# A change to a kernel

A Trainium2 kernel in Tile for eight cores. Each change is traced through the code before it is run; then its result is given, and at the end why.

## The inputs

From the reference program:

~~~python
D_MODEL = 1024
BATCH = 1
SEQ = 1024
DEPTH = 2
DEC_BATCH = 1
DEC_SEQ = 2048
PAST_LEN = 128
N_EVEN = (DEPTH + 1) // 2
N_ODD = DEPTH // 2
EPS = 1e-6
F32 = jnp.float32
S5_WIDTH = D_MODEL // 2
S5_GROUP = 16
S5_GROUPS = S5_WIDTH // S5_GROUP
S5_STATE = 64
DT_MIN = 1e-3
DT_MAX = 1e-1
RW_WIDTH = D_MODEL // 2
RW_HEAD = 64
RW_HEADS = RW_WIDTH // RW_HEAD
RW_LORA_W = 64
RW_LORA_A = 64
RW_LN_EPS = 64e-5
RW_SHIFTED = 3 * RW_WIDTH + RW_LORA_W + RW_LORA_A
EVEN_IN = 2 * S5_WIDTH + RW_SHIFTED + RW_WIDTH
EVEN_MIX = S5_WIDTH + RW_WIDTH
AT_HEADS = 16
AT_KV_HEADS = 4
AT_GROUP = AT_HEADS // AT_KV_HEADS
AT_HEAD_DIM = D_MODEL // AT_HEADS
AT_WINDOW = 128
AT_BLOCK = 128
AT_WIDTH = AT_HEADS * AT_HEAD_DIM
AT_KV_WIDTH = AT_KV_HEADS * AT_HEAD_DIM
ODD_IN = 2 * AT_WIDTH + 2 * AT_KV_WIDTH
NEG_INF = -1e30
kernel_name = "hybrid_s5_rwkv7_swa_encoder"
~~~

## The kernel

This version passes the check below. Parts that the changes do not touch are left out, as marked.

~~~python
import math
import ml_dtypes
import numpy as np
import concourse.bass as bass
import concourse.tile as tile
from concourse import mybir
F16 = mybir.dt.float16
BF = mybir.dt.bfloat16
F32 = mybir.dt.float32
AF = mybir.ActivationFunctionType
OP = mybir.AluOpType
AX = mybir.AxisListType
RG = [list(range(8))]
# ... lines 14 to 37 left out
def _host_consts():
    c = {}
    ii = np.arange(128)
    pos, blk = ii % 64, ii // 64
    same = blk[:, None] == blk[None, :]
    s, t = pos[:, None], pos[None, :]
    c["ident"] = np.eye(128, dtype=np.float16)
    cm = [(s < t), (s <= t), (s > t), (s >= t)]
    c["cum"] = np.stack([np.where(same, m - 0.5, 0.0) for m in cm], 1).astype(np.float16)
    c["half"] = np.where(blk[:, None] == np.arange(2)[None], 0.5, 0.0).astype(np.float16)
# ... lines 48 to 55 left out
    nm = np.zeros((128, 6, 2, 64), np.float32)
    r = sp
    for l, b in enumerate((1, 2, 4, 8, 16, 32)):
# ... lines 59 to 61 left out
        nm[:, l, 0] = -1.0 * up
        nm[:, l, 1] = -1.0 * lo
    c["nmask"] = nm.astype(np.float16)
    c["eye8"] = np.tile((sp == q).astype(np.float16)[:, None, :], (1, 8, 1))
# ... lines 66 to 83 left out
    nd = np.where(np.abs(rel) <= 128, -np.abs(rel), -1e30).astype(np.float32)
    al = np.tile(nd[None, :, None, :], (8, 1, 3, 1))
    al[0, :, 0, :128] = -1e30
    al[7, :, 0, 256:] = -1e30
    al[0, :, 1, :128] = -1e30
    al[7, :, 2, 256:] = -1e30
    c["nd"] = al.astype(ml_dtypes.bfloat16)
    sl = 2.0 ** (-8.0 * np.arange(1, 17) / 16)
    c["isl"] = np.tile((1 / sl)[None], (128, 1)).astype(np.float32)
    return c
SLOPES = [float(np.exp2(np.float32(-8.0 * h / 16))) for h in range(1, 17)]
def kernel(tc, ins, outs):
    nc = tc.nc
    pid = nc.partition_id()
    PE, V, S, G, Y = nc.tensor, nc.vector, nc.scalar, nc.gpsimd, nc.sync
    hc = _host_consts()
# ... lines 100 to 119 stand in the diff
                    if e[0] > 0:
# ... lines 121 to 127 stand in the diff
            t = pc.tile(list(a.shape), dt, name="c_" + name)
            idx = tuple(slice(None) for _ in a.shape)
            (eng or Y).dma_start(out=t[idx], in_=d[idx])
            return t
        ident = const("ident")
        pa = tc.sbuf_pool(name="pa", bufs=1, side="right")
        esA = ExitStack()
        pa = esA.enter_context(pa)
        KR = pa.tile([16, 63, 4, 16], F16, name="KR")
        WB = pa.tile([128, 2, 4, 32, 16], F16, name="WB")
        x = pa.tile([128, 3, 1024], BF, name="x")
        S.dma_start(out=x[:, 0], in_=ins["x_prompt"][0])
        S.dma_start(out=x[:, 1:3], in_=ins["x_sample"][0].rearrange("(j p) d -> p j d", p=128))
        pw = es.enter_context(tc.sbuf_pool(name="pw", bufs=2))
        esX = ExitStack()
        px = esX.enter_context(tc.sbuf_pool(name="px", bufs=1))
        gB = pa.tile([128, 1024], BF, name="gB")
        S.dma_start(out=gB[:], in_=ins["ev_norm"][0].partition_broadcast(128))
        p5 = esX.enter_context(tc.sbuf_pool(name="p5", bufs=1))
# ... lines 147 to 152 left out
        V.tensor_copy(identb[:], ident[:])
        def s5_setup():
# ... lines 155 to 157 left out
            Y.dma_start(out=kt[:], in_=nc.inline_tensor(hc["kt"], name="hc_kt")[:, :])
            sm = T([128, 2, 96], name="sm")
            Y.dma_start(out=sm[:], in_=nc.inline_tensor(hc["sm"], name="hc_sm")[:, :, :])
            e16 = T([16, 4, 16], name="e16")
            Y.dma_start(out=e16[:], in_=nc.inline_tensor(hc["eye16"], name="hc_e16")[:, :, :])
            ld = T([128, 4], BF, name="ld")
            for d in range(2):
                Y.dma_start(out=ld[d * 64:d * 64 + 64], in_=ins["s5_log_dt"][0, d].partition_broadcast(64))
# ... lines 166 to 168 left out
            for j, n in enumerate(("re", "im")):
                Y.dma_start(out=ar0[:, j], in_=ins["s5_a_" + n][0].rearrange("d g n -> g d n"))
                Y.dma_start(out=cr0[:, j], in_=ins["s5_c_" + n][0].rearrange("d g c n -> (g c) d n"))
                for d in range(2):
                    Y.dma_start(out=br0[d * 64:d * 64 + 64, j], in_=ins["s5_b_" + n][0, d].rearrange("g n c -> n g c"))
            db = T([16, 4, 16], BF, name="db")
            Y.dma_start(out=db[:], in_=ins["s5_d"][0].rearrange("(g c) -> g c", c=16).partition_broadcast(16))
            yield
# ... lines 177 to 179 left out
            for j in range(2):
                tp = pcb.tile([128, 128], BF, name="cb")
                PE.transpose(tp[:, 0:4], ar0[:, j].rearrange("g d n -> g (d n)"), identb[0:4, 0:4])
                PE.transpose(tp[:, 64:128], cr0[:, j].rearrange("g d n -> g (d n)"), identb[0:64, 0:64])
                V.tensor_copy(A[:, j], tp[:, 0:4])
                V.tensor_copy(C[:, j].rearrange("p g c -> p (g c)"), tp[:, 64:128])
            V.tensor_copy(B[:], br0[:])
            dt = T([128, 4], name="dt")
            S.activation(dt[:], ld[:], AF.Exp)
# ... lines 189 to 198 left out
            th = T([128, 2, 4], name="th5")
# ... lines 200 to 284 left out
            for ri in range(2):
                for gh in range(2):
                    tp = pcb.tile([128, 2, 4, 128], F16, name="cb")
# ... lines 288 to 298 left out
                    b = pcb.tile([16, 32, 16], F32, name="cb")
# ... lines 300 to 312 left out
        S.dma_start(out=wC[:], in_=W[:, :, 2560:2688])
# ... lines 314 to 316 left out
        for n, (dst, hf, off) in enumerate(((wA, 0, 1024), (wA, 1, 1536), (wB, 0, 0), (wB, 1, 2048))):
# ... lines 318 to 332 left out
        eye8 = const("eye8")
# ... lines 334 to 338 left out
        Y.dma_start(out=mu[0:64, 0:1], in_=mrow[bass.ds(pid * 64, 64)].unsqueeze(1))
        Y.dma_start(out=mu[64:128, 0:1], in_=mrow[bass.ds(pid * 64 + 512, 64)].unsqueeze(1))
        Y.dma_start(out=mu[64:128, 1:2], in_=mrow[bass.ds(pid * 64 + 1024, 64)].unsqueeze(1))
        Y.dma_start(out=mu[:, 2:3], in_=mrow[1536:1664].unsqueeze(1))
# ... lines 343 to 355 left out
        Y.dma_start(out=wlb[64:128, 128:192], in_=ins["rw_a_up"][0])
        V.tensor_copy(wl[:], wlb[:])
        bl = pc.tile([1, 192], BF, name="bl")
        for d in range(2):
            Y.dma_start(out=bl[0:1, d * 64:(d + 1) * 64], in_=ins["rw_w0"][0, d].unsqueeze(0))
        Y.dma_start(out=bl[0:1, 128:192], in_=ins["rw_a0"][0].unsqueeze(0))
# ... lines 362 to 364 left out
        for j, n in enumerate(["rw_k_k", "rw_k_a", "rw_ln_g", "rw_ln_b"]):
            Y.dma_start(out=chb[:, j], in_=ins[n][0].partition_broadcast(128))
        Y.dma_start(out=chb[:, 4], in_=ins["rw_r_k"][0, 0].partition_broadcast(128))
        chp = pc.tile([128, 6, 64], F16, name="chp")
        V.tensor_copy(chp[:, 0:5], chb[:])
        V.tensor_scalar(chp[:, 5], chb[:, 1], -1.0, 1.0, OP.mult, OP.add)
        def chv(j, n=4):
            return chp[:, j:j + 1, :].to_broadcast([128, n, 64])
        zs = pc.tile([128, 3, 2, 512], F16, name="zs")
# ... lines 374 to 376 left out
        G.memset(epsr[:], -0.5)
# ... lines 378 to 382 left out
        def rms(xin, gb, hTt, pool, sqj, ss, rs, tiles=(0, 1, 2)):
            for i in tiles:
                S.activation(sqj[:], xin[:, i], AF.Square, accum_out=ss[:, i:i + 1])
                G.tensor_scalar(ss[:, i:i + 1], ss[:, i:i + 1], 1.0 / 1024, 1e-6, OP.mult, OP.add)
                G.tensor_tensor(rs[:, i:i + 1], ss[:, i:i + 1], epsr[:, i:i + 1], OP.pow)
                xn = pool.tile([128, 1024], F16, name="xn")
                V.scalar_tensor_tensor(xn[:], xin[:, i], rs[:, i:i + 1], gb[:], OP.mult, OP.mult)
                tp = bank([128, 8, 128], F16)
                for k in range(8):
                    PE.transpose(tp[:, k], xn[:, k * 128:(k + 1) * 128], ident[:])
                S.copy(hTt[:, 0:4, i * 128:(i + 1) * 128], tp[:, 0:4])
                V.tensor_copy(hTt[:, 4:8, i * 128:(i + 1) * 128], tp[:, 4:8])
        rms(x, gB, hT, pw, sqj, ss, rs)
        def proj(dst, lhs, eng):
            pb = bank([128, 384])
            for k in range(8):
                PE.matmul(pb[:], lhsT=lhs(k), rhs=hT[:, k], start=(k == 0), stop=(k == 7))
            (S.copy if eng else V.tensor_copy)(dst, pb[:])
        proj(srcC[:], lambda k: wC[:, k], 0)
        for _ in s5s:
            pass
        def two(w, k, h):
            return w[:, k, h].rearrange("p a n -> p (a n)")
        for h in range(8):
            proj(srcA[:, h], lambda k: two(wA, k, h), h % 2)
        for h in range(8):
            proj(srcB[:, h], lambda k: two(wB, k, h), h % 2)
        LEN = [1024, 2048]
        PADL = 16
        bufs = [[px.tile([128, PADL + n + PADL], F16, name="xb%s%d" % (b, i)) for i, n in enumerate(LEN)] for b in "ABC"]
        for b in range(3):
            for i, n in enumerate(LEN):
                G.memset(bufs[b][i][:, 0:PADL], 0.0)
                G.memset(bufs[b][i][:, PADL + n:], 0.0)
        def inner(b, i):
# ... lines 418 to 425 stand in the diff
                    inc += cc.remote_dma_broadcast_einops(inner(b, i).rearrange("p (r f) -> p r f", r=8), sr[:, :, sl[i]], remote_sem=cc.sems[i], rearrange="R p S f -> S p R f")
                cc.wait_inc(cc.sems[i], inc, acquire=[inner(b, i) for b in range(3)])
        for i in range(3):
            for j in range(2):
                pb = bank([128, 512])
                for k in range(8):
                    PE.matmul(pb[:], lhsT=hT[:, k, i * 128:(i + 1) * 128], rhs=wZ[j][:, k], start=(k == 0), stop=(k == 7))
                th = pw.tile([128, 512], F32, name="zth")
                S.activation(th[:], pb[:], AF.Tanh, scale=0.5)
                V.tensor_scalar(th[:], th[:], 0.5, 0.5, OP.mult, OP.add)
                V.tensor_tensor(zs[:, i, j], pb[:], th[:], OP.mult)
        esA.close()
        pg = es.enter_context(tc.sbuf_pool(name="pg", bufs=1, side="right", reuse_waits="tile"))
        wglu = pg.tile([128, 4, 512], BF, name="wglu")
        Y.dma_start(out=wglu[:], in_=ins["s5_glu_w"][0].rearrange("(c p) n -> p c n", p=128))
        bglu = pg.tile([1, 512], BF, name="bglu")
        Y.dma_start(out=bglu[:], in_=ins["s5_glu_b"][0].unsqueeze(0))
        yar = pg.tile([128, 3, 8, 64], F16, name="yar")
        ybr = pg.tile([128, 3, 8, 64], F16, name="ybr")
        esR = ExitStack()
        pr = esR.enter_context(tc.sbuf_pool(name="pr", bufs=1, reuse_waits="tile"))
        pt = esR.enter_context(tc.sbuf_pool(name="pt", bufs=2, reuse_waits="tile"))
# ... lines 448 to 454 left out
        YB = pr.tile([128, 24, 64], F16, name="YB")
# ... lines 456 to 461 left out
        def group(seq, t0):
            base = 0 if seq == 0 else 8
            g0 = base + t0
            c0 = 2 * g0
# ... lines 466 to 469 left out
            cp = bank([128, 512])
            for j, w in enumerate((0, -1, 1)):
# ... lines 472 to 474 left out
            S.copy(twla[64:128], cp[64:128])
            yield
            rk = pt.tile([128, 4, 2, 64], F16, name="rk")
            uv = pt.tile([128, 4, 2, 64], F16, name="uv")
            for b, dst in ((0, rk), (1, uv)):
                pb = bank([128, 4, 2, 64])
                for tl in range(4):
                    for j, w in enumerate((0, -1, 1)):
                        PE.matmul(pb[:, tl], lhsT=win(b, tl, w), rhs=dg[:, b, min(j, 1)], start=(j == 0), stop=(j == 2))
                S.copy(dst[:], pb[:])
                yield
            r, k, v = rk[:, :, 0], rk[:, :, 1], uv[:, :, 1]
            sa = pt.tile([128, 4, 192], F16, name="sa")
            for hf in range(2):
# ... lines 489 to 493 left out
                th = pt.tile([128, 2, 192], F32, name="lth", bufs=1)
# ... lines 495 to 519 left out
            st = pt.tile([128, 4, 4], F32, name="st")
# ... lines 521 to 533 left out
            V.tensor_reduce(st[:, 2], rr[:], AX.X, OP.add)
            V.tensor_tensor(BV[:, g0:g0 + 4], v, st[:, 2].unsqueeze(2).to_broadcast([128, 4, 64]), OP.mult)
            yield
            AM = pt.tile([128, 4, 2, 2, 64], BF, name="AM")
            ro = pt.tile([128, 4, 2, 64], BF, name="ro")
            be = pt.tile([128, 4, 2, 64], BF, name="be")
            ka = pt.tile([128, 4, 2, 64], BF, name="ka")
            def bc(q):
                return q.unsqueeze(2).to_broadcast([128, 4, 2, 64])
# ... lines 543 to 549 left out
            yield
            FT = pt.tile([128, 4, 4, 128], BF, name="FT")
            for hf in range(2):
                tp = bank([128, 2, 4, 128], BF)
                for tl in range(2):
                    q = hf * 2 + tl
                    for j, sr in enumerate((be, ka, al, ro)):
                        PE.transpose(tp[:, tl, j], sr[:, q].rearrange("p d n -> p (d n)"), identb[:])
                S.copy(FT[:, hf * 2:hf * 2 + 2], tp[:])
            yield
            GT = pt.tile([128, 2, 4, 2, 2, 64], BF, name="GT")
            for hf in range(2):
                for d in range(2):
                    gb = bank([128, 2, 2, 2, 64])
                    dr = slice(d * 64, d * 64 + 64)
                    for tl in range(2):
                        q = hf * 2 + tl
                        for p in range(2):
                            pp = slice(p * 64, p * 64 + 64)
                            for j in range(2):
                                PE.matmul(gb[pp, tl, j], lhsT=FT[dr, q, j, pp], rhs=FT[dr, q, 2:4, pp], start=True, stop=True)
                    V.tensor_tensor(GT[:, d, hf * 2:hf * 2 + 2].rearrange("p a b c n -> p (a b) (c n)"),
                                    gb[:].rearrange("p a b c n -> p (a b) (c n)"),
                                    gmask[:, d].rearrange("p c n -> p (c n)").unsqueeze(1).to_broadcast([128, 4, 128]), OP.mult)
            yield
            def nmb(l):
                return nmask[:, l].unsqueeze(1).to_broadcast([128, 4, 2, 64])
            X = pt.tile([128, 4, 2, 64], F16, name="X", tag="X", bufs=3)
            Yt = pt.tile([128, 4, 2, 64], F16, name="Yt", tag="Yt", bufs=3)
            t3 = pt.tile([128, 4, 2, 64], F16, name="t3", tag="Pn")
            V.tensor_tensor(t3[:].rearrange("p q d n -> p d q n"), GT[:, :, :, 0, 0], nmask[:, 0].unsqueeze(2).to_broadcast([128, 2, 4, 64]), OP.mult)
            V.tensor_tensor(Yt[:].rearrange("p a b n -> p (a b) n"), t3[:].rearrange("p a b n -> p (a b) n"), eye8[:], OP.add)
            V.transpose(X[:].rearrange("p a b n -> p (a b n)"), Yt[:].rearrange("p a b n -> p (a b n)"))
            yield
            def level_op(l):
                A_ = pt.tile([128, 2, 4, 64], BF, name="lvl", bufs=4)
                V.tensor_tensor(A_[:], GT[:, :, :, 0, 0], nmask[:, l].unsqueeze(2).to_broadcast([128, 2, 4, 64]), OP.mult)
                return A_
            nxt = level_op(1)
            quad = [(q, d, slice(p * 64, p * 64 + 64)) for q in range(4) for d in range(2) for p in range(2)]
            for l in range(1, 6):
                pp = bank([128, 4, 2, 64])
                A_ = nxt
                if l < 5:
                    nxt = level_op(l + 1)
                for q, d, p in quad:
# ... lines 596 to 602 stand in the diff
                    PE.matmul(xp[:], lhsT=ident[:], rhs=X[:], start=True, stop=False, skip_group_check=True)
                    for n, (q, d, p) in enumerate(quad):
                        PE.matmul(xp[p, q, d], lhsT=Yt[p, q, d], rhs=Pn[p, q, d], start=False, stop=(n == 15), skip_group_check=True)
                    X2 = pt.tile([128, 4, 2, 64], F16, name="X", tag="X", bufs=3)
                    S.copy(X2[:], xp[:])
                yp = bank([128, 4, 2, 64])
                PE.matmul(yp[:], lhsT=ident[:], rhs=Yt[:], start=True, stop=False, skip_group_check=True)
                for n, (q, d, p) in enumerate(quad):
                    PE.matmul(yp[p, q, d], lhsT=Pn[p, q, d], rhs=Yt[p, q, d], start=False, stop=(n == 15), skip_group_check=True)
                Y2 = pt.tile([128, 4, 2, 64], F16, name="Yt", tag="Yt", bufs=3)
                S.copy(Y2[:], yp[:])
                X, Yt = X2, Y2
                yield
            mv = bank([128, 4, 2, 64])
            for q, d, p in quad:
                PE.matmul(mv[p, q, d], lhsT=GT[p, d, q, 1, 0], rhs=v[p, q], start=True, stop=True)
            S.copy(AM[:, :, :, 1], mv[:])
            yield
            nWU = pt.tile([128, 4, 2, 2, 64], BF, name="nWU")
            for hf in range(2):
                zp = bank([128, 2, 2, 2, 64])
# ... lines 624 to 630 left out
            yield
            for p in range(2):
                pp = slice(p * 64, p * 64 + 64)
                mq = bank([128, 4, 2, 64])
                PE.matmul(mq[:, :, 0], lhsT=ident[:], rhs=eye8[:, 0:4], start=True, stop=False, skip_group_check=True)
                PE.matmul(mq[:, :, 1], lhsT=identb[:], rhs=FT[:, :, 3, pp], start=False, stop=False, skip_group_check=True)
                for q in range(4):
                    for d in range(2):
                        dr = slice(d * 64, d * 64 + 64)
                        PE.matmul(mq[dr, q, 0], lhsT=nWU[pp, q, d, 0], rhs=be[pp, q, d], start=False, stop=False, skip_group_check=True)
                        PE.matmul(mq[dr, q, 1], lhsT=nWU[pp, q, d, 0], rhs=GT[pp, d, q, 0, 1], start=False, stop=(q == 3 and d == 1), skip_group_check=True)
                emv = EM[:, c0 + p:c0 + 8:2]
                V.tensor_tensor(MQ[:, c0 + p:c0 + 8:2].rearrange("p q a n -> p q (a n)"), mq[:].rearrange("p q a n -> p q (a n)"),
                                emv.unsqueeze(2).to_broadcast([128, 4, 128]), OP.mult)
                ncp = bank([128, 4, 64])
                for q in range(4):
                    for d in range(2):
                        dr = slice(d * 64, d * 64 + 64)
                        PE.matmul(ncp[dr, q], lhsT=ka[pp, q, d], rhs=v[pp, q], start=True, stop=False)
                        PE.matmul(ncp[dr, q], lhsT=be[pp, q, d], rhs=nWU[pp, q, d, 1], start=False, stop=True)
                V.tensor_tensor(NCt[:, c0 + p:c0 + 8:2], ncp[:], emv.unsqueeze(2).to_broadcast([128, 4, 64]), OP.mult)
                yield
            yl = bank([128, 4, 64])
            for q in range(4):
                for p in range(2):
                    pp = slice(p * 64, p * 64 + 64)
# ... lines 657 to 659 left out
            S.copy(YL[:, g0:g0 + 4], yl[:])
# ... lines 661 to 663 left out
            V.memset(SST[64:128, lo + n - 1], 0.0)
        def chain(seq, steps):
            lo, n = (0, 16) if seq == 0 else (16, 32)
            for i in steps:
                if i >= n - 1:
                    continue
                while (seq, i // 8) not in done or (seq, (n - 1 - i) // 8) not in done:
                    yield
                cb = pcb.tile([128, 2, 64], F32, name="cb")
                for d, (c, nx) in enumerate(((lo + i, lo + i + 1), (lo + n - 1 - i, lo + n - 2 - i))):
                    dr = slice(d * 64, d * 64 + 64)
                    PE.matmul(cb[dr, d], lhsT=MQ[dr, c, 0], rhs=SST[dr, c], start=True, stop=True)
                    V.scalar_tensor_tensor(SST[dr, nx], cb[dr, d], EM[dr, c:c + 1], NCt[dr, c], OP.mult, OP.add)
                if i % 2:
# ... lines 678 to 684 stand in the diff
                    PE.matmul(yp[p * 64:p * 64 + 64, q], lhsT=MQ[:, c, 1], rhs=SST[:, c], start=True, stop=True)
            y = pt.tile([128, n, 64], F32, name="yf", tag="EA", bufs=1)
            sq = pt.tile([128, n, 64], F32, name="ysq", tag="ER", bufs=1)
            yield
            s1 = pt.tile([128, n], F32, name="s1")
            s2 = pt.tile([128, n], F32, name="s2")
            V.tensor_tensor(y[:], yp[:], YL[:, g0:g0 + n], OP.add)
            V.tensor_reduce(s1[:], y[:], AX.X, OP.add)
            V.tensor_scalar(s1[:], s1[:], 1.0 / 64, None, OP.mult)
            V.tensor_tensor(y[:], y[:], s1[:].unsqueeze(2).to_broadcast([128, n, 64]), OP.subtract)
            yield
            S.activation(sq[:], y[:], AF.Square)
            V.tensor_reduce(s2[:], sq[:], AX.X, OP.add)
            G.tensor_scalar(s2[:], s2[:], 1.0 / 64, 64e-5, OP.mult, OP.add)
            G.tensor_tensor(s2[:], s2[:], phalf[:, 0:n], OP.pow)
            yield
            V.tensor_tensor(y[:], y[:], s2[:].unsqueeze(2).to_broadcast([128, n, 64]), OP.mult)
            G.tensor_tensor(y[:], y[:], chv(2, n), OP.mult)
            G.tensor_tensor(y[:], y[:], chv(3, n), OP.add)
            V.tensor_tensor(YB[:, g0:g0 + n], y[:], BV[:, g0:g0 + n], OP.add)
# ... lines 705 to 708 left out
        def s5_main():
            for g in range(4):
                ub = bank([128, 384])
                for sq in range(2):
# ... lines 713 to 717 left out
                    S.copy(UU[:, g, :, sq * 32:sq * 32 + J], o.rearrange("p (a j) -> p a j", a=4))
                yield
            st = []
            for ri in range(2):
                b = bank([128, 4, 96])
# ... lines 723 to 726 left out
                S.copy(t[:], b[:])
                st.append(t)
                yield
            sr, si = st
            T = [pw.tile([128, 4, 96], F32, name="s5w%d" % i, tag=("zth", "xn")[i % 2]) for i in range(4)]
            G.tensor_tensor(T[0][:], sr[:], ROT[:, 0], OP.mult)
            G.tensor_tensor(T[1][:], si[:], ROT[:, 1], OP.mult)
            G.tensor_tensor(T[0][:], T[0][:], T[1][:], OP.add)
            G.tensor_tensor(T[2][:], si[:], ROT[:, 0], OP.mult)
            G.tensor_tensor(T[3][:], sr[:], ROT[:, 1], OP.mult)
            G.tensor_tensor(T[2][:], T[2][:], T[3][:], OP.subtract)
            yield
# ... lines 739 to 741 left out
            for src, dst in ((T[0], sr), (T[2], si)):
                for h, rev in ((slice(0, 64), 0), (slice(64, 128), 1)):
                    V.tensor_tensor_scan(fl(dst, h, rev), fl(DEC, h, rev), fl(src, h, rev), 0.0, OP.mult, OP.add)
            G.tensor_tensor(T[0][:], sr[:], ROT[:, 2], OP.mult)
            G.tensor_tensor(T[1][:], si[:], ROT[:, 3], OP.mult)
            G.tensor_tensor(T[2][:], si[:], ROT[:, 2], OP.mult)
            G.tensor_tensor(T[3][:], sr[:], ROT[:, 3], OP.mult)
            yield
            V.memset(HIN[0:64, :, :, 0], 0.0)
            V.memset(HIN[64:128, :, :, 95], 0.0)
            for h, o, i in ((slice(0, 64), slice(1, 96), slice(0, 95)), (slice(64, 128), slice(0, 95), slice(1, 96))):
                V.tensor_tensor(HIN[h, 0, :, o], T[0][h, :, i], T[1][h, :, i], OP.subtract)
                V.tensor_tensor(HIN[h, 1, :, o], T[2][h, :, i], T[3][h, :, i], OP.add)
            yield
            for g in range(4):
                b = bank([96, 512])
# ... lines 758 to 761 left out
                (S.copy if g % 2 else V.tensor_copy)(YA0[:, g], b[:])
                yield
            S.activation(YAg[:].rearrange("p t (g c) -> p g t c", g=4), YA0[:].rearrange("p g (t c) -> p g t c", c=16), AF.Gelu_apprx_tanh)
        def s5_send():
            yield from s5_main()
            YAd = nc.dram_tensor("ya_scr", [3072, 64], F16)
            Y.dma_start(out=YAd[:, :].rearrange("(j t) c -> j (t c)", t=32), in_=YAg[:].rearrange("p t c -> p (t c)"))
            with tc.collective(replica_groups=RG, shared_outs=[yar[:]], sems=1) as cc:
                inc = cc.remote_dma_broadcast_einops(yar[:, 0], YAd[0:1024].rearrange("(s t) c -> t s c", t=128), remote_sem=cc.sems[0], rearrange="R t S c -> S t R c")
                for j in range(2):
                    inc += cc.remote_dma_broadcast_einops(yar[:, 1 + j], YAd[1024:3072].rearrange("(s j t) c -> j t s c", j=2, t=128)[j], remote_sem=cc.sems[0], rearrange="R t S c -> S t R c")
                cc.wait_inc(cc.sems[0], inc, acquire=[yar[:]])
        chain_init(0)
        chain_init(1)
        done = set()
        def lane(gs):
            for g in gs:
                yield from group(*g)
                done.add((g[0], g[1] // 4))
        def post(seq, first, n):
            yield from chain(seq, range(first, n))
            for q in range(n // 16):
# ... lines 784 to 795 stand in the diff
        esR.close()
# ... lines 797 to 843 stand in the diff
            PE.matmul(gb[:], lhsT=ones[:], rhs=bglu[:], start=False, stop=True)
            th = pw.tile([128, 512], F32, name="zth")
# ... lines 846 to 875 stand in the diff
                PE.matmul(b[:], lhsT=h2T[:, k, i * 128:(i + 1) * 128], rhs=w2[off][:, k], start=(k == 0), stop=(k == 7))
            return b
        def head_rstd(src, n, extra):
            sq = p2.tile([128, n, 64], F32, name="hsq%d" % n)
# ... lines 880 to 991 stand in the diff
~~~

## The check

Each version is built for the chip and then run in the instruction-level simulator with its race detector on. The run must end, and the outputs must be finite and agree with the reference within bounds. A version can fail by a data race, a semaphore race, a deadlock, NaN or inf, wrong values, a read of memory that it has not written, or a refusal by the build. The simulator fills memory that was never written with NaN and refuses most reads of bytes that still belong to an earlier tile. Tile gives a tile its slot at its first write; tiles of one tag take their slots in the order in which the code first writes them, while other ready work may be reordered; a deadlock over slots is found when the kernel is built. The race detector takes semaphore waits and drains, with what follows from them, as order. Queue order serves between TensorE's matmuls and transposes, except in the row-tile case below; on another engine it does not order a compute instruction's write after an earlier compute instruction's read, whatever the distance. It also counts as data races, when nothing orders them, two engines on one PSUM bank and 32-partition quadrant, reads included; two matmuls from different row tiles of one tiling mode into one bank and quadrant; and two Pool instructions in which different Q7 cores both read or both write the same 16 partitions, the cores being counted from each operand's start partition. A wait on an engine's compute instruction covers its earlier compute instructions. Most reads of SBUF or PSUM bytes last written under another tensor's name are refused, padding included.

## Change 1, to the kernel above

~~~diff
--- before.py
+++ after.py
@@ -100,20 +100,12 @@
     from contextlib import ExitStack
     es = ExitStack()
     with es:
-        ps = es.enter_context(tc.psum_pool(name="ps", bufs=5))
+        ps = es.enter_context(tc.psum_pool(name="ps", bufs=6))
         pcb = es.enter_context(tc.psum_pool(name="pcb", bufs=2))
         pc = es.enter_context(tc.sbuf_pool(name="pc", bufs=1))
         def bank(shape, dt=F32):
             return ps.tile(shape, dt, name="bk")
-        pdm = es.enter_context(tc.psum_pool(name="pdm", bufs=1))
-        warm = pdm.tile([128, 512], F32, name="warm")
-        def heat(n):
-            for _ in range(n):
-                PE.matmul(warm[:], lhsT=ident[:], rhs=eye8[:], start=True, stop=True)
-        def heatx(t, n):
-            for _ in range(n):
-                PE.matmul(warm[:], lhsT=ident[:], rhs=t[:], start=True, stop=True)
-        def run(streams, hot=0):
+        def run(streams):
             live = [[off, g] for off, g in streams]
             while live:
                 for e in list(live):
@@ -121,7 +113,6 @@
                         e[0] -= 1
                     elif next(e[1], "end") == "end":
                         live.remove(e)
-                heat(hot)
         def const(name, dt=F16, eng=None):
             a = hc[name]
             d = nc.inline_tensor(a, name="hc_" + name)
@@ -418,8 +409,7 @@
             return bufs[b][i][:, PADL:PADL + LEN[i]]
         sl = [slice(0, 128), slice(128, 384)]
         with tc.collective(replica_groups=RG, shared_outs=[inner(b, i) for b in range(3) for i in range(2)], sems=2) as cc:
-            for i in range(2):
-                n = [128, 256][i]
+            for i in (1, 0):
                 inc = 0
                 inc += cc.remote_dma_broadcast_einops(inner(2, i).rearrange("p (r f) -> p r f", r=8), srcC[:, sl[i]], remote_sem=cc.sems[i], repeat="R p f -> S p R f")
                 for b, sr in ((0, srcA), (1, srcB)):
@@ -596,7 +586,6 @@
                     PE.matmul(pp[p, q, d], lhsT=A_[p, d, q], rhs=X[p, q, d], start=True, stop=True)
                 Pn = pt.tile([128, 4, 2, 64], F16, name="Pn")
                 V.tensor_copy(Pn[:], pp[:])
-                heatx(X, 0)
                 yield
                 if l < 5:
                     xp = bank([128, 4, 2, 64])
@@ -678,7 +667,7 @@
                     yield
         def final(g0, n=8):
             yield
-            yp = bank([128, n, 64])
+            yp = pcb.tile([128, n, 64], F32, name="cb") if g0 == 0 else bank([128, n, 64])
             for q in range(n):
                 for p in range(2):
                     c = 2 * (g0 + q) + p
@@ -784,12 +773,12 @@
                 yield from final((0 if seq == 0 else 8) + 8 * q)
         run([(0, lane([(1, 0), (1, 4), (0, 0)])), (8, lane([(1, 12), (1, 8), (0, 4)])), (12, s5_send()), (0, post(1, 0, 32)), (0, post(0, 0, 16))])
         with tc.collective(replica_groups=RG, shared_outs=[ybr[:]], sems=2) as cc:
-            inc = cc.remote_dma_broadcast_einops(ybr[:, 0], YB[:, 0:8], remote_sem=cc.sems[0], rearrange="R t S c -> S t R c")
-            cc.wait_inc(cc.sems[0], inc, acquire=[ybr[:, 0]])
             inc = 0
             for j in range(2):
                 inc += cc.remote_dma_broadcast_einops(ybr[:, 1 + j], YB[:, 8 + j:24:2], remote_sem=cc.sems[1], rearrange="R t S c -> S t R c")
             cc.wait_inc(cc.sems[1], inc, acquire=[ybr[:, 1:3]])
+            inc = cc.remote_dma_broadcast_einops(ybr[:, 0], YB[:, 0:8], remote_sem=cc.sems[0], rearrange="R t S c -> S t R c")
+            cc.wait_inc(cc.sems[0], inc, acquire=[ybr[:, 0]])
         if DBG:
             DBG.dump("YB", YB[:])
             DBG.dump("YAg", YAg[:])
@@ -797,47 +786,60 @@
         esX.close()
         pd = es.enter_context(tc.sbuf_pool(name="pd", bufs=1, reuse_waits="tile"))
         p2 = es.enter_context(tc.sbuf_pool(name="p2", bufs=2, reuse_waits="tile"))
+        ORD = (1, 2, 0)
+        W2 = ins["od_w_in"][0].rearrange("(c p) n -> p c n", p=128)
         wo1 = pd.tile([128, 8, 1024], BF, name="wo1")
         Y.dma_start(out=wo1[:], in_=ins["ev_w_out"][0].rearrange("(c p) n -> p c n", p=128))
-        W2 = ins["od_w_in"][0].rearrange("(c p) n -> p c n", p=128)
+        x2 = [pd.tile([128, 1024], BF, name="x2_%d" % i, tag="xz%d" % i) for i in range(3)]
+        for i in ORD:
+            Y.dma_start(out=x2[i][:], in_=ins["x_prompt"][0] if i == 0 else ins["x_sample"][0, (i - 1) * 128:i * 128])
+        x1 = pd.tile([128, 3, 1024], F32, name="x1")
+        g2 = pd.tile([128, 1024], BF, name="g2")
+        Y.dma_start(out=g2[:], in_=ins["od_norm"][0].partition_broadcast(128))
+        mix = [pd.tile([128, 2, 512], F16, name="mix%d" % i, tag="mq%d" % i) for i in range(3)]
+        qT, sz = {}, {}
+        h2T = pd.tile([128, 8, 384], F16, name="h2T")
         w2 = {1024: pd.tile([128, 8, 512], BF, name="w2k")}
         w2q = pd.tile([128, 8, 1024], BF, name="w2q")
         w2z = pd.tile([128, 8, 1024], BF, name="w2z")
         for j in range(2):
             w2[j * 512] = w2q[:, :, j * 512:(j + 1) * 512]
             w2[1536 + j * 512] = w2z[:, :, j * 512:(j + 1) * 512]
-        for n, (a, b) in enumerate(((1024, 1536), (0, 512), (512, 1024), (1536, 2048), (2048, 2560))):
-            Y.dma_start(out=w2[a][:, :, :], in_=W2[:, :, a:b])
-        wo2 = pd.tile([128, 8, 1024], BF, name="wo2")
-        Y.dma_start(out=wo2[:], in_=ins["od_w_out"][0].rearrange("(c p) n -> p c n", p=128))
-        g2 = pd.tile([128, 1024], BF, name="g2")
-        Y.dma_start(out=g2[:], in_=ins["od_norm"][0].partition_broadcast(128))
         qkb = pd.tile([128, 2, 64], BF, name="qkb")
         Y.dma_start(out=qkb[:, 0], in_=ins["at_q_norm"][0].partition_broadcast(128))
         Y.dma_start(out=qkb[:, 1], in_=ins["at_k_norm"][0].partition_broadcast(128))
         skb = pd.tile([128, 16], BF, name="skb")
         Y.dma_start(out=skb[:], in_=ins["at_sink"][0].partition_broadcast(128))
+        isl = pd.tile([128, 16], F32, name="isl")
+        Y.dma_start(out=isl[:], in_=nc.inline_tensor(hc["isl"], name="hc_isl")[:, :])
+        for a, b in ((1024, 1536), (0, 512), (512, 1024), (1536, 2048), (2048, 2560)):
+            Y.dma_start(out=w2[a][:, :, :], in_=W2[:, :, a:b])
         nd = pd.tile([128, 3, 384], BF, name="nd")
         Y.dma_start(out=nd[:], in_=nc.inline_tensor(hc["nd"], name="hc_nd")[bass.ds(pid, 1)].rearrange("o p i k -> p (o i) k"))
-        isl = pd.tile([128, 16], F32, name="isl")
-        Y.dma_start(out=isl[:], in_=nc.inline_tensor(hc["isl"], name="hc_isl")[:, :])
-        x2 = pd.tile([128, 3, 1024], BF, name="x2")
-        Y.dma_start(out=x2[:, 0], in_=ins["x_prompt"][0])
-        Y.dma_start(out=x2[:, 1:3], in_=ins["x_sample"][0].rearrange("(j p) d -> p j d", p=128))
+        wo2 = pd.tile([128, 8, 1024], BF, name="wo2")
+        Y.dma_start(out=wo2[:], in_=ins["od_w_out"][0].rearrange("(c p) n -> p c n", p=128))
         gk = pd.tile([128, 64], F32, name="gk")
         V.tensor_tensor(gk[:], qkb[:, 0], qkb[:, 1], OP.mult)
         V.tensor_scalar(gk[:], gk[:], 0.125, None, OP.mult)
         sink = pd.tile([128, 16], F32, name="sink")
         V.tensor_copy(sink[:], skb[:])
-        x1 = pd.tile([128, 3, 1024], F32, name="x1")
-        mix = pd.tile([128, 3, 2, 512], F16, name="mix", tag="qT")
-        for i in range(3):
+        phalf2 = pd.tile([128, 8], F32, name="phalf2")
+        G.memset(phalf2[:], -0.5)
+        ss2 = pd.tile([128, 3], F32, name="ss2")
+        rs2 = pd.tile([128, 3], F32, name="rs2")
+        kv = pd.tile([128, 3, 2, 256], F16, name="kv")
+        kvd = [nc.dram_tensor("kvall%d" % n, [8, 128, (512, 1024)[n]], F16) for n in range(2)]
+        nb = pd.tile([128, 4, 2, 256], F16, name="nb")
+        kT = pd.tile([128, 4, 7, 128], F16, name="kT")
+        yo = pd.tile([128, 3, 1024], BF, name="yo")
+        def glu(i):
             yaf = yar[:, i].rearrange("p r c -> p (r c)")
             tp = bank([128, 4, 128], F16)
             for k in range(4):
                 PE.transpose(tp[:, k], yaf[:, k * 128:(k + 1) * 128], ident[:])
             yaT = p2.tile([128, 4, 128], F16, name="yaT")
             S.copy(yaT[:], tp[:])
+            yield
             gb = bank([128, 512])
             for k in range(4):
                 PE.matmul(gb[:], lhsT=yaT[:, k], rhs=wglu[:, k], start=(k == 0), stop=False)
@@ -846,30 +848,8 @@
             S.activation(th[:], gb[:], AF.Tanh, scale=0.5)
             V.tensor_scalar(th[:], th[:], 0.5, 0.5, OP.mult, OP.add)
             V.tensor_tensor(th[:], th[:], yaf, OP.mult)
-            V.tensor_tensor(mix[:, i, 0], th[:], zs[:, i, 0], OP.mult)
-        h2T = pd.tile([128, 8, 384], F16, name="h2T")
-        ss2 = pd.tile([128, 3], F32, name="ss2")
-        rs2 = pd.tile([128, 3], F32, name="rs2")
-        for i in range(3):
-            V.tensor_tensor(mix[:, i, 1], ybr[:, i].rearrange("p r c -> p (r c)"), zs[:, i, 1], OP.mult)
-            tp = bank([128, 8, 128], F16)
-            mf = mix[:, i].rearrange("p a n -> p (a n)")
-            for k in range(8):
-                PE.transpose(tp[:, k], mf[:, k * 128:(k + 1) * 128], ident[:])
-            mT = p2.tile([128, 8, 128], F16, name="mT")
-            S.copy(mT[:, 0:4], tp[:, 0:4])
-            V.tensor_copy(mT[:, 4:8], tp[:, 4:8])
-            for j in range(2):
-                ob = bank([128, 512])
-                for k in range(8):
-                    PE.matmul(ob[:], lhsT=mT[:, k], rhs=wo1[:, k, j * 512:(j + 1) * 512], start=(k == 0), stop=(k == 7))
-                V.tensor_tensor(x1[:, i, j * 512:(j + 1) * 512], ob[:], x2[:, i, j * 512:(j + 1) * 512], OP.add)
-            sqj2 = pw.tile([128, 1024], F16, name="sqj2", tag="zth")
-            rms(x1, g2, h2T, pw, sqj2, ss2, rs2, (i,))
-        qT = pd.tile([128, 3, 8, 128], F16, name="qT")
-        kv = pd.tile([128, 3, 2, 256], F16, name="kv")
-        kvall = nc.dram_tensor("kvall", [8, 128, 1536], F16)
-        sz = pd.tile([128, 3, 1024], F16, name="sz", tag="x2")
+            V.tensor_tensor(mix[i][:, 0], th[:], zs[:, i, 0], OP.mult)
+            yield
         def p2m(i, off):
             b = bank([128, 512])
             for k in range(8):
@@ -880,112 +860,166 @@
             S.activation(sq[:], src, AF.Square)
             r = p2.tile([128, n], F32, name="hr%d" % n)
             V.tensor_reduce(r[:], sq[:], AX.X, OP.add)
-            G.tensor_scalar(r[:], r[:], 1.0 / 64, 1e-6, OP.mult, OP.add)
+            V.tensor_scalar(r[:], r[:], 1.0 / 64, 1e-6, OP.mult, OP.add)
             G.tensor_tensor(r[:], r[:], phalf2[:, 0:n], OP.pow)
             if extra is not None:
-                G.tensor_tensor(r[:], r[:], extra, OP.mult)
+                V.tensor_tensor(r[:], r[:], extra, OP.mult)
             return r[:].unsqueeze(2).to_broadcast([128, n, 64])
-        phalf2 = pd.tile([128, 8], F32, name="phalf2")
-        G.memset(phalf2[:], -0.5)
-        for i in range(3):
+        def outproj(i):
+            V.tensor_tensor(mix[i][:, 1], ybr[:, i].rearrange("p r c -> p (r c)"), zs[:, i, 1], OP.mult)
+            tp = bank([128, 8, 128], F16)
+            mf = mix[i][:].rearrange("p a n -> p (a n)")
+            for k in range(8):
+                PE.transpose(tp[:, k], mf[:, k * 128:(k + 1) * 128], ident[:])
+            mT = p2.tile([128, 8, 128], F16, name="mT")
+            S.copy(mT[:, 0:4], tp[:, 0:4])
+            V.tensor_copy(mT[:, 4:8], tp[:, 4:8])
+            yield
+            for j in range(2):
+                ob = bank([128, 512])
+                for k in range(8):
+                    PE.matmul(ob[:], lhsT=mT[:, k], rhs=wo1[:, k, j * 512:(j + 1) * 512], start=(k == 0), stop=(k == 7))
+                V.tensor_tensor(x1[:, i, j * 512:(j + 1) * 512], ob[:], x2[i][:, j * 512:(j + 1) * 512], OP.add)
+                yield
+            sqj2 = pw.tile([128, 1024], F16, name="sqj2", tag="zth")
+            rms(x1, g2, h2T, pw, sqj2, ss2, rs2, (i,))
+            yield
             b = p2m(i, 1024)
             kview = b[:, 0:256].rearrange("p (h n) -> p h n", n=64)
+            S.copy(kv[:, i, 1], b[:, 256:512])
             r = head_rstd(kview, 4, None)
             kf = p2.tile([128, 4, 64], F32, name="kf")
             V.tensor_tensor(kf[:], kview, r, OP.mult)
             V.tensor_tensor(kv[:, i, 0].rearrange("p (h n) -> p h n", n=64), kf[:], gk[:].unsqueeze(1).to_broadcast([128, 4, 64]), OP.mult)
-            S.copy(kv[:, i, 1], b[:, 256:512])
-        with tc.collective(replica_groups=RG, shared_outs=[kvall[:, :, :]], sems=1) as cc:
-            inc = cc.remote_dma_broadcast_einops(kvall[:, :, :].rearrange("r p n -> p r n"), kv[:].rearrange("p i a n -> p (i a n)"), remote_sem=cc.sems[0], repeat="R p f -> S p R f")
-            cc.wait_inc(cc.sems[0], inc, acquire=[kvall[:, :, :]])
-        for i in range(3):
+            yield
+        def kvsend(n):
+            src = kv[:, 0] if n == 0 else kv[:, 1:3]
+            src = src.rearrange("p a n -> p (a n)") if n == 0 else src.rearrange("p i a n -> p (i a n)")
+            dst = kvd[n][:, :, :]
+            with tc.collective(replica_groups=RG, shared_outs=[dst], sems=1) as cc:
+                inc = cc.remote_dma_broadcast_einops(dst.rearrange("r p n -> p r n"), src, remote_sem=cc.sems[0], repeat="R p f -> S p R f")
+                cc.wait_inc(cc.sems[0], inc, acquire=[dst])
+            lft, rgt = (pid + 7) % 8, (pid + 1) % 8
+            for m, who, t in (((0, lft, 0), (1, rgt, 0)) if n == 0 else ((2, lft, 1), (3, rgt, 0))):
+                Y.dma_start(out=nb[:, m].rearrange("p a n -> p (a n)"), in_=kvd[n][bass.ds(who, 1), :, t * 512:(t + 1) * 512].rearrange("o p n -> p (o n)"))
+        blocks = [nb[:, 0], kv[:, 0], nb[:, 1], nb[:, 2], kv[:, 1], kv[:, 2], nb[:, 3]]
+        def qz(i):
+            qT[i] = pd.tile([128, 8, 128], F16, name="qT%d" % i, tag="mq%d" % i)
             for j in range(2):
                 b = p2m(i, j * 512)
                 qv = b[:].rearrange("p (h n) -> p h n", n=64)
                 r = head_rstd(qv, 8, isl[:, j * 8:j * 8 + 8])
+                yield
                 qn = p2.tile([128, 8, 64], F16, name="qn")
                 V.tensor_tensor(qn[:], qv, r, OP.mult)
+                yield
                 tp = bank([128, 4, 128], F16)
                 for k in range(4):
                     PE.transpose(tp[:, k], qn[:, 2 * k:2 * k + 2].rearrange("p h n -> p (h n)"), ident[:])
-                S.copy(qT[:, i, j * 4:j * 4 + 4], tp[:])
+                S.copy(qT[i][:, j * 4:j * 4 + 4], tp[:])
+                yield
+        def zz(i):
+            sz[i] = pd.tile([128, 1024], F16, name="sz%d" % i, tag="xz%d" % i)
             for j in range(2):
                 b = p2m(i, 1536 + j * 512)
                 th = pw.tile([128, 512], F32, name="zth")
                 S.activation(th[:], b[:], AF.Tanh, scale=0.5)
                 V.tensor_scalar(th[:], th[:], 0.5, 0.5, OP.mult, OP.add)
-                V.tensor_tensor(sz[:, i, j * 512:(j + 1) * 512], b[:], th[:], OP.mult)
-        nb = pd.tile([128, 4, 2, 256], F16, name="nb")
-        lft, rgt = (pid + 7) % 8, (pid + 1) % 8
-        for n, (who, t) in enumerate(((lft, 0), (rgt, 0), (lft, 2), (rgt, 1))):
-            Y.dma_start(out=nb[:, n].rearrange("p a n -> p (a n)"), in_=kvall[bass.ds(who, 1), :, t * 512:(t + 1) * 512].rearrange("o p n -> p (o n)"))
-        blocks = [nb[:, 0], kv[:, 0], nb[:, 1], nb[:, 2], kv[:, 1], kv[:, 2], nb[:, 3]]
-        kT = pd.tile([128, 4, 7, 128], F16, name="kT")
-        for n, blk in enumerate(blocks):
-            kd = p2.tile([128, 4, 2, 64], F16, name="kd")
-            for u in range(2):
-                G.tensor_copy(kd[:, :, u], blk[:, 0].rearrange("p (h n) -> p h n", n=64))
-            tp = bank([128, 4, 128], F16)
-            for h in range(4):
-                PE.transpose(tp[:, h], kd[:, h].rearrange("p u n -> p (u n)"), ident[:])
-            V.tensor_copy(kT[:, :, n], tp[:])
-        yo = pd.tile([128, 3, 1024], BF, name="yo")
-        yall = [pd.tile([128, 8, 1024], BF, name="yall%d" % i, tag=("wo1", "w2q", "w2z")[i]) for i in range(3)]
-        for i in range(3):
+                V.tensor_tensor(sz[i][:, j * 512:(j + 1) * 512], b[:], th[:], OP.mult)
+                yield
+                yield
+        def kprep(ns):
+            for n in ns:
+                blk = blocks[n]
+                kd = p2.tile([128, 4, 2, 64], F16, name="kd")
+                for u in range(2):
+                    V.tensor_copy(kd[:, :, u], blk[:, 0].rearrange("p (h n) -> p h n", n=64))
+                tp = bank([128, 4, 128], F16)
+                for h in range(4):
+                    PE.transpose(tp[:, h], kd[:, h].rearrange("p u n -> p (u n)"), ident[:])
+                S.copy(kT[:, :, n], tp[:])
+                yield
+        class St:
+            pass
+        def head(i, h, st):
             b0 = (0, 3, 4)[i]
-            mx = p2.tile([128, 16], F32, name="mx")
-            nm = p2.tile([128, 16], F32, name="nm")
-            den = p2.tile([128, 16], F32, name="den")
-            ob = [pcb.tile([128, 8, 64], F32, name="cb") for _ in range(2)]
-            def head(h, i=i, b0=b0, mx=mx, nm=nm, den=den, ob=ob):
-                hp = slice((h % 2) * 64, (h % 2) * 64 + 64)
-                sb = bank([128, 384])
-                PE.matmul(sb[:], lhsT=qT[hp, i, h // 2], rhs=kT[hp, h // 4, b0:b0 + 3], start=True, stop=True)
-                sc = p2.tile([128, 384], F32, name="sc", bufs=3)
-                V.tensor_tensor_reduce(sc[:], sb[:], nd[:, i], SLOPES[h], sink[:, h:h + 1], OP.add, OP.max, accum_out=mx[:, h:h + 1])
-                V.tensor_scalar(nm[:, h:h + 1], mx[:, h:h + 1], -1.0, None, OP.mult)
-                yield
-                pr_ = p2.tile([128, 384], F16, name="prb", bufs=3)
-                S.activation(pr_[:], sc[:], AF.Exp, bias=nm[:, h:h + 1], accum_out=den[:, h:h + 1])
-                yield
-                tp = bank([128, 3, 128], F16)
-                for k in range(3):
-                    PE.transpose(tp[:, k], pr_[:, k * 128:(k + 1) * 128], ident[:])
-                pT = p2.tile([128, 3, 128], F16, name="pT", bufs=3)
-                (S.copy if h % 3 == 2 else V.tensor_copy)(pT[:], tp[:])
-                yield
-                for k in range(3):
-                    PE.matmul(ob[h // 8][:, h % 8], lhsT=pT[:, k], rhs=blocks[b0 + k][:, 1, (h // 4) * 64:(h // 4) * 64 + 64], start=(k == 0), stop=(k == 2))
-                yield
-            run([(h, head(h)) for h in range(16)])
-            es_ = p2.tile([128, 16], F32, name="es_")
-            V.tensor_tensor(es_[:], sink[:], mx[:], OP.subtract)
+            if h == 0:
+                st.mx = p2.tile([128, 16], F32, name="mx")
+                st.nm = p2.tile([128, 16], F32, name="nm")
+                st.den = p2.tile([128, 16], F32, name="den")
+                st.og = p2.tile([128, 1024], F16, name="og")
+                st.ob = {}
+            if h % 8 == 0:
+                st.ob[h // 8] = pcb.tile([128, 8, 64], F32, name="cb")
+            mx, nm, den, ob = st.mx, st.nm, st.den, st.ob
+            hp = slice((h % 2) * 64, (h % 2) * 64 + 64)
+            sb = bank([128, 384])
+            PE.matmul(sb[:], lhsT=qT[i][hp, h // 2], rhs=kT[hp, h // 4, b0:b0 + 3], start=True, stop=True)
+            sc = p2.tile([128, 384], F32, name="sc", bufs=3)
+            V.tensor_tensor_reduce(sc[:], sb[:], nd[:, i], SLOPES[h], sink[:, h:h + 1], OP.add, OP.max, accum_out=mx[:, h:h + 1])
+            V.tensor_scalar(nm[:, h:h + 1], mx[:, h:h + 1], -1.0, None, OP.mult)
+            yield
+            pr_ = p2.tile([128, 384], F16, name="prb", bufs=3)
+            S.activation(pr_[:], sc[:], AF.Exp, bias=nm[:, h:h + 1], accum_out=den[:, h:h + 1])
+            yield
+            tp = bank([128, 3, 128], F16)
+            for k in range(3):
+                PE.transpose(tp[:, k], pr_[:, k * 128:(k + 1) * 128], ident[:])
+            pT = p2.tile([128, 3, 128], F16, name="pT", bufs=3)
+            (S.copy if h % 3 == 2 else V.tensor_copy)(pT[:], tp[:])
+            yield
+            for k in range(3):
+                PE.matmul(ob[h // 8][:, h % 8], lhsT=pT[:, k], rhs=blocks[b0 + k][:, 1, (h // 4) * 64:(h // 4) * 64 + 64], start=(k == 0), stop=(k == 2))
+            yield
+        def norm(i, j, st):
+            hs = slice(j * 8, j * 8 + 8)
+            es_ = p2.tile([128, 8], F32, name="es_")
+            V.tensor_tensor(es_[:], sink[:, hs], st.mx[:, hs], OP.subtract)
             S.activation(es_[:], es_[:], AF.Exp)
-            V.tensor_tensor(den[:], den[:], es_[:], OP.add)
-            V.reciprocal(den[:], den[:])
-            og = p2.tile([128, 1024], F16, name="og")
-            for j in range(2):
-                of = p2.tile([128, 8, 64], F32, name="of")
-                V.tensor_tensor(of[:], ob[j][:], den[:, j * 8:j * 8 + 8].unsqueeze(2).to_broadcast([128, 8, 64]), OP.mult)
-                G.tensor_tensor(og[:, j * 512:(j + 1) * 512], of[:].rearrange("p h n -> p (h n)"), sz[:, i, j * 512:(j + 1) * 512], OP.mult)
+            V.tensor_tensor(es_[:], st.den[:, hs], es_[:], OP.add)
+            V.reciprocal(es_[:], es_[:])
+            of = p2.tile([128, 8, 64], F32, name="of")
+            V.tensor_tensor(of[:], st.ob[j][:], es_[:].unsqueeze(2).to_broadcast([128, 8, 64]), OP.mult)
+            V.tensor_tensor(st.og[:, j * 512:(j + 1) * 512], of[:].rearrange("p h n -> p (h n)"), sz[i][:, j * 512:(j + 1) * 512], OP.mult)
+            yield
+        yall = {}
+        def fin(i, st):
             tp = bank([128, 8, 128], F16)
             for k in range(8):
-                PE.transpose(tp[:, k], og[:, k * 128:(k + 1) * 128], ident[:])
+                PE.transpose(tp[:, k], st.og[:, k * 128:(k + 1) * 128], ident[:])
             mT = p2.tile([128, 8, 128], F16, name="mT")
             S.copy(mT[:, 0:4], tp[:, 0:4])
             V.tensor_copy(mT[:, 4:8], tp[:, 4:8])
-            for j in range(2):
-                b = bank([128, 512])
-                for k in range(8):
-                    PE.matmul(b[:], lhsT=mT[:, k], rhs=wo2[:, k, j * 512:(j + 1) * 512], start=(k == 0), stop=(k == 7))
-                V.tensor_tensor(yo[:, i, j * 512:(j + 1) * 512], b[:], x1[:, i, j * 512:(j + 1) * 512], OP.add)
-        with tc.collective(replica_groups=RG, shared_outs=[t[:] for t in yall], sems=3) as cc:
-            for i in range(3):
-                inc = cc.remote_dma_broadcast_einops(yall[i][:], yo[:, i], remote_sem=cc.sems[i], repeat="R p f -> S p R f")
-                cc.wait_inc(cc.sems[i], inc, acquire=[yall[i][:]])
-                if i == 0:
-                    dst = outs[0][0].rearrange("(r p) d -> p r d", p=128)
-                else:
-                    dst = outs[1][0].rearrange("(r j p) d -> j p r d", p=128, j=2)[i - 1]
-                for q in range(2):
-                    (S if q else Y).dma_start(out=dst[:, q * 4:q * 4 + 4], in_=yall[i][:, q * 4:q * 4 + 4])
+            yield
+            yall[i] = pd.tile([128, 2, 8, 512], BF, name="yall%d" % i, tag=("wo1", "w2q", "w2z")[i])
+            with tc.collective(replica_groups=RG, shared_outs=[yall[i][:]], sems=2) as cc:
+                for j in range(2):
+                    b = bank([128, 512])
+                    for k in range(8):
+                        PE.matmul(b[:], lhsT=mT[:, k], rhs=wo2[:, k, j * 512:(j + 1) * 512], start=(k == 0), stop=(k == 7))
+                    V.tensor_tensor(yo[:, i, j * 512:(j + 1) * 512], b[:], x1[:, i, j * 512:(j + 1) * 512], OP.add)
+                    inc = cc.remote_dma_broadcast_einops(yall[i][:, j], yo[:, i, j * 512:(j + 1) * 512], remote_sem=cc.sems[j], repeat="R p f -> S p R f")
+                    cc.wait_inc(cc.sems[j], inc, acquire=[yall[i][:, j]])
+                    if i == 0:
+                        dst = outs[0][0].rearrange("(r p) d -> p r d", p=128)
+                    else:
+                        dst = outs[1][0].rearrange("(r j p) d -> j p r d", p=128, j=2)[i - 1]
+                    for q in range(2):
+                        Y.dma_start(out=dst[:, q * 4:q * 4 + 4, j * 512:(j + 1) * 512], in_=yall[i][:, j, q * 4:q * 4 + 4])
+            yield
+        run([(2 * n, glu(i)) for n, i in enumerate(ORD)])
+        run([(0, outproj(1)), (2, outproj(2))])
+        kvsend(1)
+        run([(0, kprep((4, 5))), (0, qz(1)), (1, qz(2)), (2, zz(1)), (3, zz(2))])
+        run([(0, outproj(0)), (0, kprep((3, 6)))])
+        kvsend(0)
+        run([(0, qz(0)), (1, zz(0)), (2, kprep((1, 0, 2)))])
+        streams = []
+        for n, i in enumerate(ORD):
+            st = St()
+            for h in range(16):
+                streams.append((16 * n + h, head(i, h, st)))
+            streams.append((16 * n + 12, norm(i, 0, st)))
+            streams.append((16 * n + 20, norm(i, 1, st)))
+            streams.append((16 * n + 22, fin(i, st)))
+        run(streams)
~~~

### Trace

1. The hunks, in order.
 - Pools: `ps` goes from 5 to 6 bufs; `pdm`, `warm`, `heat` and `heatx` go.
 - The einops collective loops over `(1, 0)`, without `n`.
 - `heatx(X, 0)` goes.
 - `final`: `yp` comes from `pcb` when `g0 == 0`.
 - The `ybr` sends swap order.
 - Phase 2: `x2`/`sz` split into tags `xz0..2` and `mix`/`qT` into `mq0..2`; loads reordered; `kvall` becomes `kvd[0..1]`.
 - Generators `glu`, `outproj`, `kvsend`, `qz`, `zz`, `kprep`, `head`, `norm` and `fin` are run with offsets.
 - Some Pool ops move to V. `yall[i]` is `[128, 2, 8, 512]` and is sent in halves.

2. PSUM count. Before: 5 + 2 + 1 = 8 banks; after: 6 + 2 = 8. The largest tiles, `bank([128, 2, 4, 128], BF)` and `[128, 8, 128]` F16, are 2048 bytes, one bank each. `heatx(X, 0)` issued nothing, and `run` loses only its `hot` argument; the printed calls pass none. The left-out lines cannot be checked for `heat`.

3. The first collective. Do slices or semaphores cross after the swap? `sl[i]`, `inner(.., i)` and `cc.sems[i]` all carry the same `i`, and `inc = 0` stands inside the loop. The printed body does not use `n`, so the swap changes only the order.

4. `final(0)`. `yp` is `[128, 8, 64]` F32, 2048 bytes, in tag `cb` with two slots. Can `chain(1)` and `yp` hold each other? Each chain `cb` is written by matmuls and read by `V.scalar_tensor_tensor` within one trip. `yp` is written from `MQ` and `SST`, which chain 0 has finished, and read by one `V.tensor_tensor`. Neither reader needs a later `cb`, so no cycle forms. A PE row tile reusing the slot follows that reader, through the slot's release.

5. `ybr`. The sample send writes `ybr[:, 1:3]` on `sems[1]`, the prompt send `ybr[:, 0]` on `sems[0]`. The counts are separate, with `inc` set afresh in each. `YB` belongs to `pr`, which closes afterwards.

6. Space. `x2` with `sz` was 6144 bytes and is now 3 × 2048; `mix` with `qT` likewise. `yall[i]` is 2 × 8 × 512 × 2 = 16384, equal to `w2q`, `w2z` and `wo1`. `es_` shrinks. There is no growth.

7. Slot sharing in `pd`. `mix[i]` is last read by the transposes in `outproj(i)`; `qT[i]` is first written in `qz(i)`, which runs later for i = 1, 2 and then 0. `x2[i]` is last read by the `V.tensor_tensor` into `x1`; `sz[i]` is first written in `zz(i)`, after it. `yall[1]` takes `w2q`'s slot, whose last reader is `qz(0)`; `yall[2]` takes `w2z`, last read in `zz(0)`; `yall[0]` takes `wo1`, last read in `outproj(0)`. All three readers precede the head run, and `shared_outs` names the tile before a peer may write.

8. First writers. `x2[i]` loads x_prompt, or x_sample rows 0:128 and 128:256, the rows of the old rearrangement. `phalf2` is memset before `head_rstd`, `gk` is built before `outproj` and `isl` is loaded before `qz`. In `outproj`, `kv[:, i, 0]` and `kv[:, i, 1]` are both filled before `kvsend`.

9. `kvsend`. For n = 1, source `kv[:, 1:3]` is `[128, 1024]` and the destination is `[128, 8, 1024]`. Slot 2 takes the left peer's t = 1, columns 512:1024, tile 2; slot 3 the right peer's t = 0, tile 1. The old code had `(lft, 2), (rgt, 1)`, the same tiles. For n = 0 the source is 512 wide, with t = 0 for both neighbours. The `Y` loads read `kvd[n]` after the acquire, so peer data has landed.

10. `kprep`. Blocks 4 and 5 read `kv`; 3 and 6 read `nb[:, 2]` and `nb[:, 3]` after `kvsend(1)`; 1, 0 and 2 come after `kvsend(0)`. Head windows 3..5, 4..6 and 0..2 are therefore all filled before the final run.

11. `outproj` and `qz` interleave. `outproj(2)` starts at round 2. `mT` and `zth` have two slots, and a third holder never waits on a younger tile. In `qz`, `b` and `r` live one round; two streams hold two `ps` banks and two `hr8` slots. `zz` consumes its bank and `th` within a stage. Nothing circular.

12. Head rounds, tile n. Head h runs its stages at rounds 16n+h to 16n+h+3.
 - First trip, n = 0: `ob[0]` is first written at round 3 and last at round 10 (head 7); `norm(.., 0)` reads it at round 12. `ob[1]` is written at rounds 11 to 18 and read at round 20.
 - Middle, n = 1: the new `ob[0]` is first written at round 19 and takes the slot freed at round 12; `ob[1]` is first written at round 27, after round 20.
 - Last, n = 2: `ob[0]` at round 35 follows the read at round 28; `ob[1]` at round 43 follows the read at round 36.

 The two slots of `cb` suffice. `mx`, `nm` and `den` for n = 2 start at rounds 32 to 33, while n = 0 ends at round 20. `og` for n = 2 starts at round 44, after `fin` at round 22.

13. Does `norm(.., 0)` read unwritten columns? It reads `mx` and `den` for 0:8; head 7's `den` comes at round 8, before round 12. For j = 1, head 15's `den` is at round 16 and its last matmul at round 18, before round 20. `den` is no longer altered in place; `es_` holds the reciprocal. The operand formula is the old one in halves.

14. PSUM accumulation in `ob`. Each head's three matmuls are issued together. The Trainium skill's PSUM page says a first matmul clears the bits of its bank and not the data, so finished heads survive. `norm(0)` reads one bank while PE writes the other. The `sb` matmuls alternate row tiles 0 and 64, but each has its own bank, and reuse follows V's read of the old tile.

15. Operand legality. The moved V ops are SBUF only: `tensor_scalar` and `tensor_tensor` on `r`, the `kd` copies and the `og` product. Pool keeps `pow` on `r`, in SBUF. `S.copy(kT..., tp)` reads PSUM, which ScalarE may do, and each V op here has at most one PSUM input.

16. `fin`. The new thing is compute inside `with tc.collective`, twice. Half j writes `yo[:, i, j half]`, sends it to `yall[i][:, j]` on `sems[j]`, and waits for that `inc` before `Y` copies it out. Could half 1's send overlap half 0's read? The regions `[:, 0]` and `[:, 1]` are disjoint. Does a peer wait in a ring? Every core emits the same order, and half 0's send needs nothing from half 1. Output slices are `[128, 4, 512]` on both sides; the two q and two j values cover all 8 × 1024. How the builder places matmuls inside a collective is not shown by the printed lines.

17. Weighing. No fault was found. The riskiest new access is the early read of `ob[0]` by `norm(.., 0)` with only two `cb` slots, closed by `streams.append((16 * n + 12, norm(i, 0, st)))` ahead of the next tile's first write at 16n+19. The remaining doubts are builder behaviour around compute in the `fin` collectives and any left-out use of `heat`. The forecast is a pass.

Verdict before the run: it passes the check (chance of passing: 82 in 100).

### Result

The version passed the check.

## Why change 1 passed

A near version deadlocked:

~~~text
concourse.bass_interp.DeadlockException: Deadlock detected!
Tile qT_5085 (needed by I-5346, InstTensorCopy from kernel.py::919) is waiting for a slot of tag 'qT' (without tag= or offset=, a tile's tag is its name) of pool 'pd' (bufs=1); all of that tag's slots are held by mix_5055.
Tile sz_5087 (needed by I-5361, InstTensorTensor from kernel.py::927) is waiting for a slot of tag 'x2' of pool 'pd' (bufs=1); all of that tag's slots are held by x2_5049.
Tile zth_5424 (needed by I-5425, InstActivation from kernel.py::925) is waiting for a slot of tag 'zth' (without tag= or offset=, a tile's tag is its name) of pool 'pw' (bufs=2); all of that tag's slots are held by zth_5358, zth_5393.
[cut]
~~~

From that version to this one (the hunks that bear on the fault; 2 others are left out):

~~~diff
--- before.py
+++ after.py
@@ -791,11 +791,12 @@
         wo1 = pd.tile([128, 8, 1024], BF, name="wo1")
         Y.dma_start(out=wo1[:], in_=ins["ev_w_out"][0].rearrange("(c p) n -> p c n", p=128))
-        x2 = pd.tile([128, 3, 1024], BF, name="x2")
-        Y.dma_start(out=x2[:, 1:3], in_=ins["x_sample"][0].rearrange("(j p) d -> p j d", p=128))
-        Y.dma_start(out=x2[:, 0], in_=ins["x_prompt"][0])
+        x2 = [pd.tile([128, 1024], BF, name="x2_%d" % i, tag="xz%d" % i) for i in range(3)]
+        for i in ORD:
+            Y.dma_start(out=x2[i][:], in_=ins["x_prompt"][0] if i == 0 else ins["x_sample"][0, (i - 1) * 128:i * 128])
         x1 = pd.tile([128, 3, 1024], F32, name="x1")
         g2 = pd.tile([128, 1024], BF, name="g2")
         Y.dma_start(out=g2[:], in_=ins["od_norm"][0].partition_broadcast(128))
-        mix = pd.tile([128, 3, 2, 512], F16, name="mix", tag="qT")
+        mix = [pd.tile([128, 2, 512], F16, name="mix%d" % i, tag="mq%d" % i) for i in range(3)]
+        qT, sz = {}, {}
         h2T = pd.tile([128, 8, 384], F16, name="h2T")
         w2 = {1024: pd.tile([128, 8, 512], BF, name="w2k")}
@@ -827,8 +828,6 @@
         ss2 = pd.tile([128, 3], F32, name="ss2")
         rs2 = pd.tile([128, 3], F32, name="rs2")
-        qT = pd.tile([128, 3, 8, 128], F16, name="qT")
         kv = pd.tile([128, 3, 2, 256], F16, name="kv")
         kvd = [nc.dram_tensor("kvall%d" % n, [8, 128, (512, 1024)[n]], F16) for n in range(2)]
-        sz = pd.tile([128, 3, 1024], F16, name="sz", tag="x2")
         nb = pd.tile([128, 4, 2, 256], F16, name="nb")
         kT = pd.tile([128, 4, 7, 128], F16, name="kT")
@@ -850,5 +849,5 @@
             V.tensor_scalar(th[:], th[:], 0.5, 0.5, OP.mult, OP.add)
             V.tensor_tensor(th[:], th[:], yaf, OP.mult)
-            V.tensor_tensor(mix[:, i, 0], th[:], zs[:, i, 0], OP.mult)
+            V.tensor_tensor(mix[i][:, 0], th[:], zs[:, i, 0], OP.mult)
             yield
         def p2m(i, off):
@@ -868,7 +867,7 @@
             return r[:].unsqueeze(2).to_broadcast([128, n, 64])
         def outproj(i):
-            V.tensor_tensor(mix[:, i, 1], ybr[:, i].rearrange("p r c -> p (r c)"), zs[:, i, 1], OP.mult)
+            V.tensor_tensor(mix[i][:, 1], ybr[:, i].rearrange("p r c -> p (r c)"), zs[:, i, 1], OP.mult)
             tp = bank([128, 8, 128], F16)
-            mf = mix[:, i].rearrange("p a n -> p (a n)")
+            mf = mix[i][:].rearrange("p a n -> p (a n)")
             for k in range(8):
                 PE.transpose(tp[:, k], mf[:, k * 128:(k + 1) * 128], ident[:])
@@ -881,5 +880,5 @@
                 for k in range(8):
                     PE.matmul(ob[:], lhsT=mT[:, k], rhs=wo1[:, k, j * 512:(j + 1) * 512], start=(k == 0), stop=(k == 7))
-                V.tensor_tensor(x1[:, i, j * 512:(j + 1) * 512], ob[:], x2[:, i, j * 512:(j + 1) * 512], OP.add)
+                V.tensor_tensor(x1[:, i, j * 512:(j + 1) * 512], ob[:], x2[i][:, j * 512:(j + 1) * 512], OP.add)
                 yield
             sqj2 = pw.tile([128, 1024], F16, name="sqj2", tag="zth")
@@ -906,4 +905,5 @@
         blocks = [nb[:, 0], kv[:, 0], nb[:, 1], nb[:, 2], kv[:, 1], kv[:, 2], nb[:, 3]]
         def qz(i):
+            qT[i] = pd.tile([128, 8, 128], F16, name="qT%d" % i, tag="mq%d" % i)
             for j in range(2):
                 b = p2m(i, j * 512)
@@ -917,7 +917,8 @@
                 for k in range(4):
                     PE.transpose(tp[:, k], qn[:, 2 * k:2 * k + 2].rearrange("p h n -> p (h n)"), ident[:])
-                S.copy(qT[:, i, j * 4:j * 4 + 4], tp[:])
+                S.copy(qT[i][:, j * 4:j * 4 + 4], tp[:])
                 yield
         def zz(i):
+            sz[i] = pd.tile([128, 1024], F16, name="sz%d" % i, tag="xz%d" % i)
             for j in range(2):
                 b = p2m(i, 1536 + j * 512)
@@ -925,5 +926,5 @@
                 S.activation(th[:], b[:], AF.Tanh, scale=0.5)
                 V.tensor_scalar(th[:], th[:], 0.5, 0.5, OP.mult, OP.add)
-                V.tensor_tensor(sz[:, i, j * 512:(j + 1) * 512], b[:], th[:], OP.mult)
+                V.tensor_tensor(sz[i][:, j * 512:(j + 1) * 512], b[:], th[:], OP.mult)
                 yield
                 yield
~~~

The easiest place to break is the slot sharing in `pd` (bufs=1), since outproj for prompt tile 0 is coded after `qz(1)`, `qz(2)`, `zz(1)` and `zz(2)`. A tile's slot is released only after all its accessors.

In the near version one `mix` held all three tiles under tag 'qT', and one `x2` held all three under tag 'x2'. The first write of `qT` in `qz(1)` needed that slot, yet `outproj(0)` still had to write and read `mix[:, 0]`. The first write of `sz` in `zz(1)` likewise waited for `outproj(0)` to read `x2[:, 0]`. The message names both pairs: `mix_5055` holds 'qT' and `x2_5049` holds 'x2'.

The two held `zth` tiles are `zz`'s `th`, which cannot be released before the `sz` write. `sqj2` in `outproj(0)` uses the same tag, but it stands after that stage's reads of `mix` and `x2`, so it cannot be what keeps them held. Before those reads `outproj(0)` needs `ps` banks, and the waiting `qz` and `zz` stages hold `ps` banks too. The full ring is cut from the message, so this last link is only likely.

Here `tag="mq%d" % i` and `tag="xz%d" % i` give each i its own slot. `qT[1]` waits only for `outproj(1)`, which comes earlier in the code; the same holds for i = 2 and i = 0. The rule comes from the message and the stated slot rules. The near version gave no program, so nothing reaches a chip.

The trace in hindsight. The forecast was right. Step 7 decided it: `mix[i]` is last read in `outproj(i)` before `qT[i]` is first written in `qz(i)`, and `x2[i]` before `sz[i]`. It did not say that one undivided tile would close a cycle through `outproj(0)`, and step 17 ranked the `cb` slots above it.

Step 11 is false in "`outproj` and `qz` interleave": no `run` call holds both. `outproj(1)` and `outproj(2)` run first, then `qz(1)` and `qz(2)`, then `outproj(0)`, then `qz(0)`. Step 1 is false in listing `kvsend` among the generators run with offsets: it has no `yield` and is called directly between the `run` calls.

The recounts of step 12 hold: 3, 10, 12; 11 to 18, 20; 19, 27; 35, 43.

The pass settles the doubts over matmuls inside `fin`'s collective and over a left-out use of `heat`; those rested on unseen lines or builder behaviour.

To carry over. When work on several tiles is split into stages reordered per tile, check each bufs=1 tag shared between an early and a late tile: if one tile spans all indices, its last accessor may sit in code after the next holder's first write. Give each index its own tag, or trace the whole release.
